# A change to a kernel

A Trainium2 kernel in Tile. Each change is traced through the code before it is run; then its result is given, and at the end why.

## The inputs

From the reference program:

~~~python
D_MODEL = 1024
BATCH = 1
SEQ = 512
DEPTH = 2
BLOCK_Q = 128
EPS = 1e-6
NEG_INF = -1e30
ROPE_THETA = 10000.0
MLA_HEADS = 8
MLA_Q_RANK = 256
MLA_KV_RANK = 128
MLA_NOPE = 64
MLA_ROPE = 32
MLA_QK = MLA_NOPE + MLA_ROPE
MLA_V = 64
SB_HEADS = 8
SB_DIM = 64
SB_WIDTH = SB_HEADS * SB_DIM
FOX_HEADS = 16
FOX_DIM = 64
FOX_WIDTH = FOX_HEADS * FOX_DIM
D_FF = ((8 * D_MODEL // 3 + 255) // 256) * 256
EVEN_IN = MLA_Q_RANK + MLA_KV_RANK + MLA_ROPE + 3 * SB_WIDTH
EVEN_OUT = MLA_HEADS * MLA_V + SB_WIDTH
ODD_IN = 3 * FOX_WIDTH + FOX_HEADS
ODD_OUT = FOX_WIDTH
DEPTH_2 = 1
N_MEM = 256
MLSTM_HEADS = 4
MLSTM_HEAD_DIM = D_MODEL // MLSTM_HEADS
MLSTM_DIM = MLSTM_HEADS * MLSTM_HEAD_DIM
MLSTM_CHUNK = 128
CONV_WIDTH = 4
SGU_GROUPS = 8
SGU_GROUP_DIM = D_MODEL // SGU_GROUPS
SGU_DIM = SGU_GROUPS * SGU_GROUP_DIM
SGU_CHUNK = 128
N_BRANCH = 2
IN_WIDTHS = (2 * MLSTM_DIM, MLSTM_DIM, MLSTM_DIM, MLSTM_HEADS, MLSTM_HEADS, SGU_DIM, SGU_DIM, N_BRANCH * D_MODEL)
def setup_inputs(seed=0):
    out = dict(first_inputs(seed))
    for name, value in second_inputs(seed + 1).items():
        if name != "x":
            out[name + "_2"] = value
    return out
def setup_inputs(seed=0):
    import zlib
    import numpy as np
    out = dict(_drawn_inputs(seed))
    spreads = {}
    factors = {'l0_mla_q_a_norm': 3.482,
     'l0_mla_q_norm': 2.677,
     'l0_mla_k_norm': 2.927,
     'norm_mix_g_2': 4.083,
     'b_gate_2': 8.0,
     'conv_b_2': 35.214,
     'mh_norm_g_2': 8.0,
     'sgu_norm_g_2': 5.923,
     'b_s_2': 5.2,
     'norm_x_g_2': 8.0,
     'norm_mem_g_2': 8.0,
     'norm_moe_g_2': 3.078,
     'b_rg_2': 29.988,
     'b_re_2': 19.912,
     'norm_f_g_2': 7.947}
    for name, (base, spread) in spreads.items():
        noise = np.random.default_rng([zlib.crc32(name.encode()), seed]).standard_normal(out[name].shape)
        drawn = base * np.exp(spread * noise) if base else spread * noise
        out[name] = __import__('jax').numpy.asarray(drawn.astype(out[name].dtype))
    for name, factor in factors.items():
        out[name] = (out[name] * factor).astype(out[name].dtype)
    return out
~~~

## The kernel

This version passes the check below. Parts that the changes do not touch are left out, as marked.

~~~python
from contextlib import ExitStack
import concourse.bass as bass
import concourse.tile as tile
from concourse import mybir
F32 = mybir.dt.float32
F32R = mybir.dt.float32r
BF = mybir.dt.bfloat16
I32 = mybir.dt.int32
U32 = mybir.dt.uint32
AF = mybir.ActivationFunctionType
ALU = mybir.AluOpType
AX = mybir.AxisListType
PSUM = bass.MemoryType.PSUM
D = 1024
# ... lines 15 to 22 left out
class K:
    def __init__(self, ctx, tc, a, o):
# ... lines 25 to 29 left out
        self.tmp = self.wstack.enter_context(tc.tile_pool(name="tmp", bufs=2))
        self.act = self.wstack.enter_context(tc.tile_pool(name="act", bufs=1))
        self.wp = self.wstack.enter_context(tc.tile_pool(name="wp", bufs=1))
        self.ps = e(tc.tile_pool(name="ps", bufs=4, space=PSUM))
# ... lines 34 to 48 left out
    def table(self, name):
        self.tc.keep_in_program_order(self.nc.scalar.preload_act_table_set(name))
    def at(self):
        return self.pa.tile([128, 512], F32, name="at", tag="at")
    def mm(self):
        return self.ps.tile([128, 512], F32, name="mm", tag="mm")
# ... lines 55 to 88 left out
        mt(ps, ahi, bhi, start=start, stop=False)
        mt(ps, ahi, blo, start=False, stop=False)
        mt(ps, alo, bhi, start=False, stop=stop)
    def ws(self, *args, **kw):
        for _ in self.ws_steps(*args, **kw):
            pass
    def ws_steps(self, src, nk, C, hT, evac, N=512):
        nj = C // 128
        ps = [None] * nj
        for piece in self.wload(src, nk, C):
# ... lines 99 to 108 left out
        for _ in self.ts_steps(*args, **kw):
            pass
    def ts_steps(self, src, nk, C, hT, evac, nt=4, first=False, last=False, whole=False, bank=None):
        ps = [None] * nt
# ... lines 113 to 121 left out
        for size in sizes:
            group = [kk for _ in range(size) for kk in next(pieces)]
            for t in range(nt):
                if group[0][0] == 0:
                    ps[t] = (bank or self.mm)()
                for k, hi, lo in group:
                    ah, al = hT(k)
                    sl = slice(t * 128, (t + 1) * 128)
# ... lines 130 to 135 left out
    def rstd(self, out, ss, n, act=False):
        nc = self.nc
        w = ss.shape[-1]
        P = ss.shape[0]
        v = self.tmp.tile([128, 8], F32, name="rs_v", tag="rs_v")[:P, :w]
        r = self.tmp.tile([128, 8], F32, name="rs_r", tag="rs_r")[:P, :w]
        q = self.tmp.tile([128, 8], F32, name="rs_q", tag="rs_q")[:P, :w]
        tt = nc.vector.tensor_tensor
        nc.vector.tensor_scalar(v, ss, 1.0 / n, EPS, op0=ALU.mult, op1=ALU.add)
        if act:
            nc.scalar.activation(r, v, AF.Ln)
            nc.scalar.activation(r, r, AF.Exp, scale=-0.5)
        else:
            nc.vector.tensor_scalar(r.bitcast(I32), v.bitcast(I32), -0.5, 1597463007.0, op0=ALU.mult, op1=ALU.add)
        for i in range(1 if act else 3):
            if w == 1:
                nc.vector.scalar_tensor_tensor(q, r, v, r, op0=ALU.mult, op1=ALU.mult)
            else:
                tt(out=q, in0=r, in1=r, op=ALU.mult)
                tt(out=q, in0=q, in1=v, op=ALU.mult)
            nc.vector.tensor_scalar(q, q, -0.5, 1.5, op0=ALU.mult, op1=ALU.add)
            tt(out=out if act or i == 2 else r, in0=r, in1=q, op=ALU.mult)
    def bcast(self, src, n, name, pool=None, tag=None, eng=None, bufs=1):
        t = (pool or self.tmp).tile([128, n], F32, name=name, tag=tag or name, bufs=bufs)
        (eng or self.nc.gpsimd).dma_start(t[:], bass.AP(tensor=src.tensor, offset=src.offset, ap=[[0, 128], [1, n]]))
        return t
    def norm_tile(self, src, gb, n=D, act=True):
        nc = self.nc
        xn = self.tmp.tile([128, D], F32, name="xn", tag="xn")[:, :n]
        ss = self.tmp.tile([128, 1], F32, name="ss", tag="ss", bufs=4)
        nc.scalar.activation(xn, src, AF.Square, accum_out=ss[:])
        rs = self.tmp.tile([128, 1], F32, name="rs", tag="rs", bufs=4)
# ... lines 168 to 170 left out
    def split_out(self, ps, hi, lo):
        self.nc.scalar.copy(hi, ps)
        self.nc.vector.tensor_tensor(out=lo, in0=ps, in1=hi.bitcast(F32), op=ALU.subtract)
# ... lines 174 to 193 left out
    def ffn(self, g, wgu, wdn):
        nc = self.nc
        gb = self.bcast(g, D, "gb")
        with self.tc.tile_pool(name="ff", bufs=1) as fp:
# ... lines 198 to 208 left out
            hT = self.norm_T(gb)
            for (b0, b1) in ((0, 6), (6, 11)):
                hs = []
                for b in range(b0, b1):
# ... lines 213 to 225 left out
                    if b == 0:
                        ps = [self.mm() for _ in range(4)]
                        for t in range(2):
                            sl = slice(t * 256, (t + 1) * 256)
                            for j in range(4):
                                js = slice(j * 128, (j + 1) * 128)
                                for k in range(8):
                                    bh, bl = hT(k)
                                    self.mm3(ps[j][:, sl], w0[k][0][:, js], w0[k][1][:, js], bh[:, sl], bl[:, sl], k == 0, k == 7)
                                if t == 1:
                                    evac(j, ps[j])
                    else:
                        self.ws(wgu[b], 8, 512, hT, evac)
                nk = 2 * (b1 - b0)
                for half in range(2):
                    def evac2(t, ps):
                        xs = self.x[:, t, half * 512:(half + 1) * 512]
                        nc.vector.tensor_tensor(out=xs, in0=xs, in1=ps[:], op=ALU.add)
                    self.ts(wdn[half][:, 2 * b0:2 * b1, :], nk, 512, lambda k: (hs[k][0][:], hs[k][1][:]), evac2, last=b0 > 0 and half == 1)
# ... lines 245 to 249 left out
    def attn_steps(self, pool, pairs):
        nc = self.nc
        po = {}
        def logits(s):
# ... lines 254 to 257 left out
            for h in range(2):
# ... lines 259 to 265 left out
                nc.scalar.activation(p[:, :n], ps[:, :n], AF.Exp, bias=nm[:], accum_out=l[:])
                nc.vector.reciprocal(l[:], l[:])
                nc.vector.tensor_scalar(p[:, :n], p[:, :n], l[:], None, op0=ALU.mult)
                out.append(p)
            return out
        def turn(s, ps):
            i = s % 4
            out = []
            for h, p in enumerate(ps):
# ... lines 275 to 280 left out
                out.append(pT)
            return out
        def values(s, pTs):
            v, ohi, olo = pairs[s // 4][3:]
            i = s % 4
            if i == 0:
                po[s // 4] = self.mm()
            o = po[s // 4]
            for h, pT in enumerate(pTs):
                for b in range(i + 1):
                    nc.tensor.matmul(o[h * 64:(h + 1) * 64, i * 128:(i + 1) * 128], v(h, b), pT[:, b * 128:(b + 1) * 128], start=b == 0, stop=b == i)
            if i == 3:
                self.split_out(o[:], ohi, olo)
        n = 4 * len(pairs)
        p = logits(0)
        for s in range(n):
            yield s
            pn = logits(s + 1) if s + 1 < n else None
            yield s
            pT = turn(s, p)
            yield s
            values(s, pT)
            p = pn
    def sb_head(self, pool, q, k, v, po):
        nc = self.nc
        sps = {}
        for kb in (3, 2, 1, 0):
            n = 512 - kb * 128
            z = self.mm()
# ... lines 310 to 325 left out
    def sincos(self, pool, pos, keep):
# ... lines 327 to 332 left out
        for i, f in enumerate(INV_FREQ):
# ... lines 334 to 377 left out
    def even_(self):
        nc, a, tc = self.nc, self.a, self.tc
        ex = tc.tile_pool
        hT = self.norm_T(self.bcast(a["l0_attn_norm"], D, "gb"), act=False)
# ... lines 382 to 391 left out
        self.table("natural_log_exp_and_others")
        with ex(name="e_act", bufs=1) as ea:
# ... lines 394 to 399 left out
            with ex(name="e_pre", bufs=1) as ep:
                qag = self.bcast(a["l0_mla_q_a_norm"], 256, "qag", ep)
                kvg = self.bcast(a["l0_mla_kv_a_norm"], 128, "kvg", ep)
                qg = self.bcast(a["l0_mla_q_norm"], 96, "qg", ep)
                kg = self.bcast(a["l0_mla_k_norm"], 96, "kg", ep)
# ... lines 405 to 413 left out
                def ev_a(t, ps):
# ... lines 415 to 418 left out
                    scr = ep.tile([128, 32], F32, name="scr", tag="scr", bufs=2)
                    nc.scalar.activation(scr[:], pj[:, 384:], AF.Square, accum_out=krs[:, t:t + 1])
                    nc.vector.tensor_tensor(out=krr[:, t, 64:], in0=pj[:, 384:], in1=kg[:, 64:], op=ALU.mult)
                    self.rope(ep, krr[:, t:t + 1, :], t, 1)
                self.ts(a["w_a"], 8, 416, hT, ev_a, first=True)
# ... lines 424 to 429 left out
                self.ws(a["w_sbk"], 8, 512, hT, lambda j, ps: self.copy(j, sk[:, j, :], ps[:]))
                for g in range(2):
                    def ev_uq(t, ps):
                        x = ep.tile([128, 4, 96], F32, name="qtm", tag="qtm", bufs=3)
                        sc = ep.tile([128, 4, 96], F32, name="qsc", tag="qsc", bufs=2)
                        ss = ep.tile([128, 4], F32, name="ss4", tag="ss4", bufs=2)
                        p3 = ps[:, :384].rearrange("p (h d) -> p h d", d=96)
                        nc.scalar.activation(sc[:], p3, AF.Square)
                        nc.scalar.copy(x[:], p3)
                        nc.vector.tensor_reduce(out=ss[:], in_=sc[:], op=ALU.add, axis=AX.X)
                        self.rstd(ss[:], ss[:], 96, True)
                        nc.gpsimd.tensor_tensor(out=x[:], in0=x[:], in1=qg[:, None, :].to_broadcast([128, 4, 96]), op=ALU.mult)
                        self.rope(ep, x[:], t, 4)
                        nc.vector.tensor_tensor(out=x[:], in0=x[:], in1=ss[:, :, None].to_broadcast([128, 4, 96]), op=ALU.mult)
                        self.heads_T(x, 4, 96, mq[:, 4 * g:4 * g + 4], t)
                    uq = self.ts_steps(a["w_uq"][g], 2, 384, lambda k: (cqh[:, k], cql[:, k]), ev_uq, bank=self.at)
                    def ev_kv(t, ps):
                        x = ep.tile([128, 4, 96], F32, name="ktm", tag="qtm", bufs=3)
                        sc = ep.tile([128, 4, 96], F32, name="ksc", tag="qsc", bufs=2)
                        ss = ep.tile([128, 4], F32, name="ss4", tag="ss4", bufs=2)
                        p3 = ps[:, :256].rearrange("p (h d) -> p h d", d=64)
                        nc.scalar.activation(sc[:, :, :64], p3, AF.Square)
                        nc.scalar.copy(x[:, :, :64], p3)
                        nc.vector.tensor_copy(mv[:, t, g * 256:(g + 1) * 256], ps[:, 256:])
                        nc.vector.tensor_reduce(out=ss[:], in_=sc[:, :, :64], op=ALU.add, axis=AX.X)
                        nc.vector.tensor_scalar(ss[:], ss[:], krs[:, t:t + 1], None, op0=ALU.add)
                        self.rstd(ss[:], ss[:], 96, True)
                        nc.gpsimd.tensor_tensor(out=x[:, :, :64], in0=x[:, :, :64], in1=kg[:, None, :64].to_broadcast([128, 4, 64]), op=ALU.mult)
                        nc.vector.tensor_tensor(out=x[:, :, :64], in0=x[:, :, :64], in1=ss[:, :, None].to_broadcast([128, 4, 64]), op=ALU.mult)
                        nc.gpsimd.tensor_tensor(out=x[:, :, 64:], in0=krr[:, t:t + 1, 64:].to_broadcast([128, 4, 32]), in1=ss[:, :, None].to_broadcast([128, 4, 32]), op=ALU.mult)
                        self.heads_T(x, 4, 96, mk[:, 4 * g:4 * g + 4], t)
                    ukv = self.ts_steps(a["w_ukv"][g], 1, 512, lambda k: (ckh[:, k], ckl[:, k]), ev_kv, bank=self.at)
                    if g == 0:
                        fill = self.ws_steps(a["w_sbq"], 8, 512, hT, ev_sq)
                    else:
                        fill = self.ts_steps(a["w_sbv"], 8, 512, hT, lambda t, ps: self.copy(t, sv[:, t, :], ps[:]))
                    for steps in (uq, ukv, fill):
                        for _ in steps:
                            pass
            ohi, olo = self.new_T()
            with ex(name="e_at", bufs=1) as ep:
# ... lines 471 to 473 left out
                steps = self.attn_steps(ep, pairs)
                for pr in range(4):
                    for s in steps:
                        if s == 4 * pr + 3:
                            break
                    po = self.mm()
# ... lines 480 to 482 left out
                    self.split_out(po[:], ohi[:, 4 + pr], olo[:, 4 + pr])
                for s in steps:
                    pass
        self.out_proj(a["l0_w_o"], [ohi[:, k] for k in range(8)], [olo[:, k] for k in range(8)])
    def odd(self):
        nc, a, tc = self.nc, self.a, self.tc
        self.table("natural_log_exp_and_others")
        hT = self.norm_T(self.bcast(a["l1_attn_norm"], D, "gb"))
        with tc.tile_pool(name="o_act", bufs=1) as oa:
            v = oa.tile([128, 4, D], F32, name="fv")
# ... lines 493 to 501 left out
            for b in range(2):
# ... lines 503 to 506 left out
                tm.append(t)
            def vproj(b, **kw):
                return self.ts_steps(a["w_fv"][b], 8, 512, hT, lambda t, ps: self.copy(t, v[:, t, b * 512:(b + 1) * 512], ps[:]), **kw)
            for _ in vproj(0, first=True):
                pass
            with tc.tile_pool(name="o_f", bufs=1) as of:
# ... lines 513 to 531 left out
                self.ws(a["w_f"], 8, 128, hT, ev_f)
# ... lines 533 to 536 left out
            with tc.tile_pool(name="o_at", bufs=1) as ep:
                qk = {}
                def proj(b):
                    for n in "qk":
                        qk[n, b] = ep.tile([128, 4, 512], F32, name="f" + n, tag="f" + n, bufs=2)
                    def ev(t, ps):
                        x = tm[t % 2]
                        ss = ep.tile([128, 8], F32, name="ss8", tag="ss8", bufs=2)
                        p3 = ps[:].rearrange("p (h d) -> p h d", d=64)
                        nc.scalar.activation(x[:, :, :64], p3, AF.Square)
                        nc.vector.tensor_reduce(out=ss[:], in_=x[:, :, :64], op=ALU.add, axis=AX.X)
                        self.rstd(ss[:], ss[:], 64, True)
                        nc.vector.tensor_tensor(out=x[:, :, :64], in0=p3, in1=ss[:, :, None].to_broadcast([128, 8, 64]), op=ALU.mult)
                        hs = slice(b * 4, b * 4 + 4)
                        nc.gpsimd.tensor_copy(x[:, 0:4, 64:65], dec[:, t, hs][:, :, None])
                        nc.gpsimd.tensor_copy(x[:, 4:8, 65:66], ndec[:, t, hs][:, :, None])
                        for i, (n, gg) in enumerate((("q", gq), ("k", gk))):
# ... lines 554 to 562 left out
                    return self.ts_steps(a["w_fqk"][b], 8, 512, hT, ev, whole=True)
# ... lines 564 to 569 left out
                for _ in proj(0):
# ... lines 571 to 578 left out
    def mixer(self):
        nc, a, tc = self.nc, self.a, self.tc
        g = nc.gpsimd
        tt = nc.vector.tensor_tensor
        stt = nc.vector.scalar_tensor_tensor
        self.table("natural_log_exp_and_others")
        hT = self.norm_T(self.bcast(a["m_norm_mix"], D, "gb"))
        with tc.tile_pool(name="m_act", bufs=1) as ma:
# ... lines 587 to 589 left out
            vb = ma.tile([128, 4, D], F32, name="vb")
# ... lines 591 to 604 left out
            for blk in range(2):
                self.ts(a["m_w_v"][blk], 8, 512, hT, lambda t, ps: self.copy(t, v[:, t, 2 * blk:2 * blk + 2, :256], ps[:].rearrange("p (h d) -> p h d", d=256)), first=blk == 0)
            with tc.tile_pool(name="m_if", bufs=1) as mi:
# ... lines 608 to 614 left out
                rs = mi.tile([4, 512], F32, name="reset")
# ... lines 616 to 621 left out
                g.memset(rs[:], 1.0)
                g.memset(rs[:].rearrange("p (c t) -> p c t", t=128)[:, :, 0:1], 0.0)
# ... lines 624 to 629 left out
                def ev_if(j, ps):
# ... lines 631 to 637 left out
                    nc.vector.tensor_tensor_scan(b[:], rs[:], z[:], 0.0, op0=ALU.mult, op1=ALU.add)
                    tt(out=R[0:4, :], in0=ig[:], in1=b[:], op=ALU.subtract)
                    for c in range(4):
                        sl = slice(c * 128, (c + 1) * 128)
                        e = slice(c * 128 + 127, c * 128 + 128)
                        nc.vector.tensor_tensor_scan(G[:, sl], zero[:, sl], R[0:4, sl], m[:, c:c + 1], op0=ALU.add, op1=ALU.max)
                        tt(out=m[:, c + 1:c + 2], in0=b[:, e], in1=G[:, e], op=ALU.add)
                    for c in range(4):
                        sl = slice(c * 128, (c + 1) * 128)
                        e = slice(c * 128 + 127, c * 128 + 128)
                        nG = mi.tile([4, 1], F32, name="nG", tag="nG", bufs=2)
                        nc.vector.tensor_scalar(nG[:], G[:, e], -1.0, None, op0=ALU.mult)
                        nc.scalar.activation(R[32:36, sl], G[:, sl], AF.Exp, bias=m[:, c:c + 1], scale=-1.0)
                        nc.scalar.activation(R[96:100, sl], R[0:4, sl], AF.Exp, bias=nG[:])
# ... lines 652 to 664 left out
                self.ws(a["m_w_if"], 8, 128, hT, ev_if)
            self.table("exp_and_others")
            mw = tc.tile_pool(name="m_w", bufs=1)
            self.mark("m.conv")
            with mw as mp:
                def conv(dst, blk):
                    def ev(j, ps):
                        T = blk * 4 + j
                        f = T % 8
                        ac = mp.tile([128, 512], F32, name="ac", tag="ac", bufs=2)
# ... lines 675 to 677 left out
                        th = mp.tile([128, 512], F32, name="th", tag="th", bufs=2)
                        nc.scalar.activation(th[:], ac[:], AF.Tanh)
                        stt(dst[:, :, f, :], th[:].rearrange("p (c t) -> p c t", t=128), 1.0, ac[:].rearrange("p (c t) -> p c t", t=128), op0=ALU.add, op1=ALU.mult)
                    self.ws(a["m_w_qk"][blk], 8, 512, hT, ev)
# ... lines 682 to 684 left out
                mhg = self.bcast(a["m_mh_norm"], D, "gb2", mp)
                nc.vector.tensor_scalar(mhg[:], mhg[:], 0.25, None, op0=ALU.mult)
                for c in range(4):
                    num = mp.tile([128, 4, 257], F32, name="num", tag="num", bufs=1)
                    ss = mp.tile([128, 4], F32, name="mss", tag="mss", bufs=2)
                    for h in range(4):
# ... lines 691 to 693 left out
                        E = mp.tile([128, 128], F32, name="E", tag="E", bufs=3)
# ... lines 695 to 709 left out
                        if c < 3:
# ... lines 711 to 713 left out
                            kw = mp.tile([128, 256], F32, name="kw", tag="kw", bufs=2)
# ... lines 715 to 722 left out
                        sq = mp.tile([128, 256], F32, name="msq", tag="kw", bufs=2)
                        nc.scalar.activation(sq[:], num[:, h, :256], AF.Square, accum_out=ss[:, h:h + 1])
                    r = mp.tile([128, 4], F32, name="mr", tag="mr", bufs=2)
                    r2 = mp.tile([128, 4], F32, name="mr2", tag="mr2", bufs=2)
# ... lines 727 to 731 left out
                    tt(out=ss[:], in0=ss[:], in1=r2[:], op=ALU.mult)
                    self.rstd(r2[:], ss[:], 256)
# ... lines 734 to 737 left out
                def gelu2(x, ps, th):
                    nc.scalar.copy(x, ps)
                    nc.scalar.activation(th, ps, AF.Square)
# ... lines 741 to 745 left out
                for blk in range(2):
                    def ev_sv(t, ps):
                        th = mp.tile([128, 512], F32, name="th", tag="th", bufs=2)
                        gelu2(vb[:, t, blk * 512:(blk + 1) * 512], ps[:], th[:])
                    self.ts(a["m_w_sv"][blk], 8, 512, hT, ev_sv)
                self.mark("m.sgu")
                sgg = self.bcast(a["m_sgu_norm"], D, "gb")
                for t in range(4):
                    xs = vb[:, t, :]
                    sc = self.tmp.tile([128, D], F32, name="xn", tag="xn")
                    s1 = mp.tile([128, 1], F32, name="sgs", tag="sgs", bufs=2)
                    s2 = mp.tile([128, 1], F32, name="sgr", tag="sgr", bufs=2)
                    nc.scalar.activation(sc[:], xs, AF.Square, scale=0.5, accum_out=s1[:])
                    self.rstd(s2[:], s1[:], D)
                    nc.vector.tensor_scalar(s2[:], s2[:], 0.5, None, op0=ALU.mult)
                    stt(xs, xs, s2[:], sgg[:], op0=ALU.mult, op1=ALU.mult)
                wsT = mp.tile([128, 8, 128], F32, name="wsT", tag="num", bufs=1)
# ... lines 763 to 766 left out
                mk = mp.tile([128, 128], F32, name="keep", tag="E", bufs=3)
# ... lines 768 to 775 left out
                for blk in range(2):
                    def ev_u(t, ps):
                        th = mp.tile([128, 512], F32, name="th", tag="th", bufs=2)
                        x = mp.tile([128, 512], F32, name="ux", tag="ac", bufs=2)
# ... lines 780 to 782 left out
                    self.ts(a["m_w_u"][blk], 8, 512, hT, ev_u)
                def gate(w, dst, bias, after=None):
                    for blk in range(2):
                        if bias is not None:
                            gb = self.bcast(bias[blk * 512:(blk + 1) * 512], 512, *(("gb2", mp) if blk else ("gb",)))
                        def ev(t, ps):
                            th = mp.tile([128, 512], F32, name="th", tag="th", bufs=2)
# ... lines 790 to 798 left out
                        self.ts(w[blk], 8, 512, hT, ev, last=after is not None)
# ... lines 800 to 804 left out
                for blk, old in enumerate(("kT", "va")):
# ... lines 806 to 811 left out
            self.cross_mem(ma.tile([128, 2, D], F32, name="mem", tag="C"))
            self.out_proj(a["m_w_out"], *[[yT[k // 4][:, i, k % 4] for k in range(8)] for i in range(2)])
    def cross_mem(self, mem):
        nc, a = self.nc, self.a
        self.table("natural_log_exp_and_others")
# ... lines 817 to 821 left out
        gm = self.bcast(a["x_norm_mem"], D, "gb2", xm)
# ... lines 823 to 825 left out
    def cross(self, n1, n2, n3):
        nc, a, tc = self.nc, self.a, self.tc
        tt = nc.vector.tensor_tensor
        with tc.tile_pool(name="x_act", bufs=1) as xa:
            kT = xa.tile([128, 8, 256], F32, name="xkT")
            v = xa.tile([128, 2, D], F32, name="xv")
# ... lines 832 to 838 left out
            self.pieces, self.rings, self.next_piece = [], [], 0
# ... lines 840 to 842 left out
            self.ring(n1, "ring1", side="right")
            self.mark("x.q")
            hT = self.norm_T(self.bcast(a["x_norm_x"], D, "gb"))
            for b in range(2):
                self.ws(a["x_w_q"][b], 8, 512, hT, lambda j, ps: self.copy(j, qT[:, 4 * b + j, :], ps[:]))
            ohi, olo = self.new_T()
            self.mark("x.attn")
            def logits(s):
# ... lines 851 to 857 left out
                p = xa.tile([128, 256], F32, name="xp", tag="xp", bufs=5)
                l = xa.tile([128, 1], F32, name="xl", tag="xl", bufs=4)
                nc.scalar.activation(p[:], ps[:, :256], AF.Exp, bias=nm[:], scale=0.0625, accum_out=l[:])
# ... lines 861 to 863 left out
            def values(s, p):
                h, i = s // 4, s % 4
                if i == 0:
                    po[h] = [self.mm(), self.mm()]
# ... lines 868 to 870 left out
                pT = xa.tile([128, 256], F32, name="xpT", tag="xp", bufs=5)
# ... lines 872 to 875 left out
                if i == 3:
                    for d in range(2):
                        self.split_out(po[h][d][:], ohi[:, 2 * h + d], olo[:, 2 * h + d])
            po = {}
            p = [logits(0)]
            for s in range(16):
                if s < 15:
                    p.append(logits(s + 1))
                values(s, p[s])
        self.ring(n2, "ring2", side="right")
        self.out_proj(a["x_w_o"], [ohi[:, k] for k in range(8)], [olo[:, k] for k in range(8)])
    def piece(self):
        i = self.next_piece
        if i >= len(self.order):
            return
        self.next_piece += 1
        i %= self.total
        for n, pool in self.rings:
            if i < n:
                break
            i -= n
        t = pool.tile([128, 2, D], F32, name="ring", tag="ring", bufs=n)
        p, r = self.order[self.next_piece - 1]
        src = self.a["e_w13"][p, r] if r < 8 else self.a["e_w2"][p, r - 8]
        self.nc.sync.dma_start(t[:].rearrange("p a b -> p (a b)"), src.rearrange("p a b -> p (a b)") if r < 8 else src.rearrange("p f h c -> p (f h c)"))
        self.pieces.append(t)
    def expert_regs(self, j):
        sl = lambda b: self.regs[0:1, b:b + 16][:, bass.ds(j, 1)]
        sp = [mybir.EngineType.SP]
        return (self.nc.values_load(sl(1), engines=sp, min_val=0, max_val=15),
                self.nc.values_load(sl(17), engines=sp, min_val=0, max_val=1))
    def load_one(self, t, reg, r):
        if r < 4:
            s = self.a["e_w13"][bass.ds(reg[0], 1), 2 * r:2 * r + 2, :, bass.ds(reg[1], 1), :].rearrange("a k p b f -> p (a k b) f")
# ... lines 910 to 918 stand in the diff
            self.piece()
    def moe(self, out):
        nc, a, tc = self.nc, self.a, self.tc
        g = nc.gpsimd
        tt = nc.vector.tensor_tensor
        stt = nc.vector.scalar_tensor_tensor
        ts = nc.vector.tensor_scalar
        red = nc.vector.tensor_reduce
        e = self.ctx.enter_context
        T, E = 64, 32
        ma = e(tc.tile_pool(name="moe_a", bufs=1, side="right"))
        code = ma.tile([128, 4, E], F32, name="code")
        gate = ma.tile([128, 4, E // 2, 3], F32, name="gate")
        ohb = ma.tile([128, 16, E + 1], BF, name="ohb")
        regs = ma.tile([128, 49], I32, name="regs")
# ... lines 934 to 941 left out
        slot = ma.tile([128, 4, E], F32, name="slot")
# ... lines 943 to 945 left out
        def gather(sel, early=False):
            xe = []
            def rows(ps, k0, ts_, flat=False):
                for k in range(2):
                    ks = slice((k0 + k) * 128, (k0 + k + 1) * 128)
# ... lines 951 to 954 left out
            if early:
                for k0 in (0, 2):
                    first.append(self.at())
                    rows(first[-1], k0, (0, 1), True)
                yield xe
            for k0 in range(0, 8, 2):
# ... lines 961 to 966 left out
                xe.append(xp.tile([128, 2, 256], F32, name="xe", tag="xe", bufs=4))
                for k in range(2):
                    o, col = ps[:, k * 256:(k + 1) * 256], gc[:, k0 + k:k0 + k + 1]
                    if k0 % 4:
                        ts(xe[-1][:, k, :], o, col, None, op0=ALU.mult)
                    else:
                        nc.scalar.mul(xe[-1][:, k, :], o, col)
                yield xe
        with tc.tile_pool(name="moe_r", bufs=1, side="right") as mr:
            def T_(shape, name, dt=F32):
                return mr.tile(shape, dt, name=name)
            bias = self.bcast(a["e_b"], 36, "e_bias", mr)
# ... lines 979 to 981 left out
            rs = T_([128, 4], "rs")
# ... lines 983 to 991 left out
            for t in range(4):
                xt = self.x[:, t, :]
                ss = mr.tile([128, 1], F32, name="ss", tag="ss", bufs=4)
                hT = mr.tile([128, 8, 128], F32, name="rhT", tag="rhT", bufs=2)
                for k0 in (0, 4):
# ... lines 997 to 999 left out
                    self.copy(k0 // 4 if t < 2 else 0, hT[:, k0:k0 + 4, :], pt[:].rearrange("p (k c) -> p k c", c=128))
                nc.scalar.activation(sel[:].rearrange("p t a s -> p (t a s)"), xt, AF.Square, accum_out=ss[:])
                self.rstd(rs[:, t:t + 1], ss[:], D, True)
                ps = self.at()
                for k in range(8):
                    nc.tensor.matmul(ps[:, :36], hT[:, k, :], wr[:, k, :], start=k == 0, stop=k == 7)
                stt(L[:, t, :], ps[:, :36], rs[:, t:t + 1], bias[:], op0=ALU.mult, op1=ALU.add)
            self.wstack.close()
            hx = e(tc.tile_pool(name="moe_h", bufs=1, reuse_waits="tile"))
            xp = e(tc.tile_pool(name="moe_x", bufs=1, reuse_waits="tile"))
            hs = [[hx.tile([128, D], F32R, name=f"h{n}{t}") for n in "hl"] for t in range(4)]
            for t in range(4):
                xt, (hh, hl) = self.x[:, t, :], hs[t]
                nc.scalar.copy(hh[:], xt)
                g.tensor_tensor(out=hl[:], in0=xt, in1=hh[:].bitcast(F32), op=ALU.subtract)
            self.ring(self.n3, "ring3")
# ... lines 1016 to 1037 left out
            with tc.high_priority(offset=200):
                steps = gather(lambda t: sel[:, t].rearrange("p a s -> p (a s)"), True)
                for r in (slice(0, 2), slice(2, 4)):
                    choose(r)
                    pr = self.mm()
# ... lines 1043 to 1048 left out
                    xe = next(steps)
# ... lines 1050 to 1063 left out
            tt(out=dn[:], in0=dn[:], in1=rs[:], op=ALU.mult)
            tt(out=e2[:], in0=e2[:], in1=rs[:], op=ALU.mult)
# ... lines 1066 to 1068 left out
            nc.vector.tensor_copy(gate[:, :, :, 2], bc(rs, E // 2))
# ... lines 1070 to 1073 left out
        self.table("silu_and_others")
        mp = e(tc.tile_pool(name="moe_w", bufs=1, side="right", reuse_waits="tile"))
        self.mp, self.xp = mp, xp
        def hidden(pg, pu, gs, r):
            sg = mp.tile([128, 512], F32, name="sg", tag="sgm", bufs=1)
# ... lines 1079 to 1081 left out
        def turn(sg):
            pt = self.mm()
            for f in range(4):
                pe.transpose(pt[:, f * 128:(f + 1) * 128], sg[:, f * 128:(f + 1) * 128], self.ident[:])
            hT = mp.tile([128, 4, 128], F32, name="hT", tag="hT", bufs=1)
            nc.scalar.copy(hT[:].rearrange("p f s -> p (f s)"), pt[:])
            return hT
        def scatter(sel, cols, n):
            pt = self.tr()
            for t in range(4):
                pe.transpose(pt[:, t * 128:(t + 1) * 128], sel(t).bitcast(F32), self.ident[:])
            sT = mp.tile([128, 512], F32R, name="sT", tag="sT", bufs=2)
            nc.scalar.copy(sT[:], pt[:])
            pc = self.tr()
            for t in range(4):
                pe.matmul(pc[:, :n], sel(t).bitcast(F32), cols(t), start=t == 0, stop=t == 3)
            gs = mp.tile([128, 3], F32, name="gs", tag="gs", bufs=2)
            nc.vector.tensor_copy(gs[:, :n], pc[:, :n])
            return sT, gs
# ... lines 1101 to 1118 stand in the diff
            pr_ = mp.tile([128, 4, E], F32, name="pr_j", tag="pr_j", bufs=1)
            cj = mp.tile([128, 4], F32, name="c_j", tag="c_j", bufs=1)
            gj = mp.tile([128, 4, 2], F32, name="g_j", tag="g_j", bufs=1)
            o3 = oh[:, None, :E].to_broadcast([128, 4, E])
            tt(out=pr_[:], in0=code[:], in1=o3, op=ALU.mult)
            red(out=cj[:], in_=pr_[:], op=ALU.add, axis=AX.X)
            ts(cj[:], cj[:], oh[:, E:E + 1], None, op0=ALU.subtract)
            for t in range(4):
                tt(out=pr_[:, t].rearrange("p (a b) -> p a b", b=2), in0=gate[:, t, :, 0:2], in1=oh[:, :E].rearrange("p (a b) -> p a b", b=2), op=ALU.mult)
            red(out=gj[:, :, 0], in_=pr_[:], op=ALU.add, axis=AX.X)
            nc.vector.tensor_copy(gj[:, :, 1], gate[:, :, 0, 2])
            sel = ma.tile([128, 4, 128], F32R, name="sel_j", tag="sel", bufs=1)
            tt(out=sel[:], in0=cj[:, :, None].to_broadcast([128, 4, 128]), in1=io[:, None, :].to_broadcast([128, 4, 128]), op=ALU.is_equal)
            xe = []
            for i in range(2):
                xs = mp.tile([128, 512], F32, name="xs_j", tag=("yh", "yl")[i], bufs=1)
                ps = self.at()
                sl = slice(i * 512, (i + 1) * 512)
                for t in range(4):
                    pe.matmul(ps[:], sel[:, t, :], hs[t][0][:, sl], start=t == 0, stop=False)
                    pe.matmul(ps[:], sel[:, t, :], hs[t][1][:, sl], start=False, stop=t == 3)
                self.copy(i, xs[:], ps[:])
                pt = self.tr()
                for k in range(4):
                    pe.transpose(pt[:, k * 128:(k + 1) * 128], xs[:, k * 128:(k + 1) * 128], self.ident[:])
                k4 = slice(4 * i, 4 * i + 4)
                xe.append(xp.tile([128, 4, 128], F32, name="xe_j", tag="xe", bufs=4))
                tt(out=xe[i][:], in0=pt[:].rearrange("p (k s) -> p k s", s=128), in1=gc[:, k4, None].to_broadcast([128, 4, 128]), op=ALU.mult)
            return (xe,) + scatter(lambda t: sel[:, t, :], lambda t: gj[:, t, :], 2)
        def block(rows, weights):
            xe, sT, gs = rows
            pg, pu = self.mm(), self.mm()
            for k in range(0, 8, 2):
                w = weights(k // 2)
                for kk in range(2):
                    for o, c in ((pg, 0), (pu, 512)):
                        pe.matmul(o[:], xe[k // 4][:, k % 4 + kk, :], w[:, kk, c:c + 512], start=k + kk == 0, stop=k + kk == 7)
            sg = hidden(pg, pu, gs[:, 0:1], gs[:, 1:2])
            hT = turn(sg)
            ys = []
            for i in range(2):
                py = self.mm()
                w = weights(4 + i)[:].rearrange("p a (b c) -> p (a b) c", c=512)
                for f in range(4):
                    pe.matmul(py[:], hT[:, f, :], w[:, f], start=f == 0, stop=f == 3)
                ys.append(split_y(i, py))
            return sT, ys
        def split():
            h = E // 2
            w = mp.tile([128, 4, E], F32, name="sp_w", tag="sgm", bufs=1)
            few = mp.tile([128, 2, h], F32, name="sp_q", tag="pr_j", bufs=1)
# ... lines 1170 to 1183 left out
            w2 = w[:, :, :h]
            stt(w2, s1, 1.0, few[:, 0:1].to_broadcast([128, 4, h]), op0=ALU.is_ge, op1=ALU.mult)
            tt(out=s1, in0=s1, in1=w2, op=ALU.add)
            ts(w2, s2, 1.0, 64.0, op0=ALU.is_ge, op1=ALU.mult)
            ts(w[:, :, h:], s2, 64.0, -128.0, op0=ALU.is_gt, op1=ALU.mult)
            tt(out=s2, in0=s2, in1=w2, op=ALU.add)
            tt(out=s2, in0=s2, in1=w[:, :, h:], op=ALU.add)
        def further():
            q = xp.tile([128, 16, E], F32, name="ov_q", tag="xe", bufs=4)[:]
            tmp = mp.tile([128, 5, E], F32, name="ov", tag="pr_j", bufs=1)[:]
# ... lines 1194 to 1217 left out
        def take():
            w = self.pieces.pop(0)
            return w
# ... lines 1221 to 1228 left out
        def pair(P, sel):
            sT, gs = scatter(lambda t: sel[:, t, P % 2], lambda t: gate[:, t, P, :], 3)
            if P < 2:
                nc.vector.tensor_copy(gs[T:, 0:1], gs[T:, 1:2])
            else:
                ts(gs[:, 1:2], gs[:, 1:2], gs[:, 0:1], second[:, P:P + 1], op0=ALU.subtract, op1=ALU.mult)
                tt(out=gs[:, 0:1], in0=gs[:, 0:1], in1=gs[:, 1:2], op=ALU.add)
            return sT, gs
        def parts(P):
            if P < 2:
                return [(0, T, slice(0, 1)), (T, T, slice(1, 2))]
            x = nc.values_load(regs[0:1, 33 + P:34 + P], engines=[mybir.EngineType.PE], min_val=0, max_val=1)
            return [(0, 32, bass.ds(x, 1)), (32, 32, slice(0, 1)), (64, 64, slice(1, 2))]
        last = iter(())
        def over():
            ws = [self.place() for _ in range(2)]
            n_over = nc.values_load(regs[0:1, 0:1], min_val=0, max_val=15)
            with tc.For_i(0, n_over, 1) as j:
                reg = self.expert_regs(j)
# ... lines 1248 to 1254 stand in the diff
                self.final(out)
            self.mark(f"moe{Q}.{pr}")
            runs = parts(P)
            pg, pu = self.mm(), self.mm()
            for k in range(8):
                next(last, None)
                w = take()
                for o, c in ((pg, 0), (pu, 512)):
                    for s0, n, h in runs:
                        pe.matmul(o[s0:s0 + n, :], xe[k // 2][:, k % 2, 128 * pr + s0:128 * pr + s0 + n], w[:, h, c:c + 512], start=k == 0, stop=k == 7)
                self.piece()
                if not pr and k in (0, 2, 4):
                    next(steps, None)
                if P == 0 and k == 6:
# ... lines 1269 to 1274 stand in the diff
            if pr and Q < 7:
                next(steps)
            if P < 15:
                cols = pair(P + 1, sel)
            if P == 0:
                split()
# ... lines 1281 to 1298 stand in the diff
        over()
    def place(self):
        n, pool = self.rings[0]
        return pool.tile([128, 2, D], F32, name="ring", tag="ring", bufs=n)
    def final(self, out):
        nc, mp = self.nc, self.mp
# ... lines 1305 to 1326 stand in the diff
                    nc.scalar.mul(o, o, rs[:, t:t + 1])
                else:
                    nc.vector.tensor_scalar(o, o, rs[:, t:t + 1], None, op0=ALU.mult)
                (nc.sync if t % 2 else nc.scalar).dma_start(self.o_out[t], o)
    def out_proj(self, w, hi, lo):
        self.mark("out_proj")
        for half in range(2):
            def ev(t, ps):
                xs = self.x[:, t, half * 512:(half + 1) * 512]
                self.nc.vector.tensor_tensor(out=xs, in0=xs, in1=ps[:], op=ALU.add)
            self.ts(w[half], 8, 512, lambda k: (hi[k], lo[k]), ev, last=half == 1)
TWO_PI = 6.283185307179586
PI_LO = 3.1415925
ROUND = 12582912.0
CW = [6.28125, 0.0019350051879882812, 3.0199159819e-07]
INV_FREQ = [1.0, 0.5623413324356079, 0.3162277638912201, 0.17782793939113617, 0.10000000149011612, 0.05623413249850273,
            0.03162277489900589, 0.017782794311642647, 0.009999999776482582, 0.005623413249850273, 0.003162277629598975,
            0.0017782794311642647, 0.0010000000474974513, 0.000562341301701963, 0.0003162277571391314, 0.00017782794020604342]
def pack(i):
    import numpy as np
    w = {}
    def blk(m, c):
        k, f = m.shape
        return np.ascontiguousarray(m.reshape(k // 128, 128, f // c, c).transpose(2, 1, 0, 3))
# ... lines 1351 to 1356 left out
    u = i["l0_mla_w_kv_up"].reshape(128, 2, 4, 2, 64).transpose(0, 1, 3, 2, 4).reshape(128, 1024)
    w["w_ukv"] = blk(u, 512)
    for l in ("l0", "l1"):
        g, u = i[l + "_w_gate"], i[l + "_w_up"]
        gu = np.stack([g.reshape(1024, 11, 256), u.reshape(1024, 11, 256)], 2).reshape(1024, 11 * 512)
# ... lines 1362 to 1368 left out
    z = np.zeros((1024, 28), np.float32)
    w["m_w_if"] = blk(np.concatenate([win[:, 4096:4100], z, win[:, 4100:4104], np.zeros((1024, 92), np.float32)], 1), 128)[0]
# ... lines 1371 to 1374 left out
    w["m_conv_w"] = np.ascontiguousarray(i["conv_w_2"][0].reshape(4, 16, 128).transpose(2, 1, 0))
    w["m_conv_b"] = np.ascontiguousarray(i["conv_b_2"][0].reshape(16, 128).T)
    w["m_w_sT"] = np.ascontiguousarray(i["w_s_2"][0].transpose(2, 0, 1))
    w["m_b_sT"] = np.ascontiguousarray(i["b_s_2"][0].T)
    w["m_b_if"] = np.ascontiguousarray(i["b_if_2"])
    w["m_b_gate"] = np.ascontiguousarray(i["b_gate_2"])
    w["m_norm_mix"] = np.ascontiguousarray(i["norm_mix_g_2"])
    w["m_mh_norm"] = np.ascontiguousarray(i["mh_norm_g_2"])
    w["m_sgu_norm"] = np.ascontiguousarray(i["sgu_norm_g_2"])
    w["x_w_q"] = blk(i["w_xq_2"][0], 512)
    w["x_w_k"] = blk(i["w_xkv_2"][0][:, :1024], 512)
    w["x_w_v"] = blk(i["w_xkv_2"][0][:, 1024:], 512)
    w["x_w_o"] = blk(i["w_xo_2"][0], 512)
    w["x_mem"] = np.ascontiguousarray(i["mem_2"])
    w["x_norm_x"] = np.ascontiguousarray(i["norm_x_g_2"])
    w["x_norm_mem"] = np.ascontiguousarray(i["norm_mem_g_2"])
    w["e_norm_c"] = np.ascontiguousarray(i["norm_moe_g_2"].reshape(8, 128).T)
    w["norm_f"] = np.ascontiguousarray(i["norm_f_g_2"])
    w["e_b"] = np.concatenate([i["b_rg_2"][0], i["b_re_2"][0]])
# ... lines 1394 to 1401 stand in the diff
    w["w_f"] = blk(np.pad(win[:, 3072:], ((0, 0), (0, 112))), 128)[0]
    for n in ("l1_fox_f_bias", "l1_fox_q_norm", "l1_fox_k_norm", "x", "positions", "l0_attn_norm", "l0_mla_q_a_norm", "l0_mla_kv_a_norm", "l0_mla_q_norm", "l0_mla_k_norm", "l0_ffn_norm", "l1_attn_norm", "l1_ffn_norm"):
        w[n] = np.ascontiguousarray(i[n])
    return w
def build(ctx, tc, a, out):
    k = K(ctx, tc, a, out)
    nc = tc.nc
    x3 = a["x"][0].rearrange("(t p) d -> p t d", p=128)
    for t in range(4):
        nc.sync.dma_start(k.x[:, t, :], x3[:, t, :])
    k.even()
    k.ffn(a["l0_ffn_norm"], a["l0_w_gu"], a["l0_w_dn"])
    k.odd()
    k.ffn(a["l1_ffn_norm"], a["l1_w_gu"], a["l1_w_dn"])
    k.mixer()
    k.cross(7, 1, 8)
    k.moe(out)
def kernel(**inputs):
    import numpy as np
    import concourse.bacc as bacc
    from concourse.bass_utils import run_bass_kernel_spmd
    arrays = pack({n: np.asarray(v) for n, v in inputs.items()})
    nc = bacc.Bacc("TRN2", target_bir_lowering=False, num_devices=1)
    a = {n: nc.dram_tensor(n, v.shape, mybir.dt.from_np(v.dtype), kind="ExternalInput").ap() for n, v in arrays.items()}
    out = nc.dram_tensor("out", (1, S, D), F32, kind="ExternalOutput").ap()
# ... lines 1427 to 1430 left out
~~~

## The check

Each version is built for the chip and then run in the instruction-level simulator with its race detector on. The run must end, and the outputs must be finite and agree with the reference within bounds. A version can fail by a data race, a semaphore race, a deadlock, NaN or inf, wrong values, a read of memory that it has not written, or a refusal by the build. The simulator fills memory that was never written with NaN and refuses most reads of bytes that still belong to an earlier tile. Tile gives a tile its slot at its first write; tiles of one tag take their slots in the order in which the code first writes them, while other ready work may be reordered; a deadlock over slots is found when the kernel is built. The race detector takes semaphore waits and drains, with what follows from them, as order. Queue order serves between TensorE's matmuls and transposes, except in the row-tile case below; on another engine it does not order a compute instruction's write after an earlier compute instruction's read, whatever the distance. It also counts as data races, when nothing orders them, two engines on one PSUM bank and 32-partition quadrant, reads included; two matmuls from different row tiles of one tiling mode into one bank and quadrant; and two Pool instructions in which different Q7 cores both read or both write the same 16 partitions, the cores being counted from each operand's start partition. A wait on an engine's compute instruction covers its earlier compute instructions. Most reads of SBUF or PSUM bytes last written under another tensor's name are refused, padding included.

## Change 1, to the kernel above

~~~diff
--- before.py
+++ after.py
@@ -910,9 +910,9 @@
             self.nc.sync.dma_start(t[:], s)
         else:
             t4 = t[:].rearrange("p a (b c) -> p (a b) c", c=512)
-            for f in range(2):
-                s = self.a["e_w2"][bass.ds(reg[0], 1), 2 * (r - 4) + f, :, :, bass.ds(reg[1], 1), :].rearrange("a p f b c -> p (a f b) c")
-                self.nc.sync.dma_start(t4[:, 2 * f:2 * f + 2], s)
+            for q in range(2):
+                s = self.a["e_w2"][bass.ds(reg[0], 1), 2 * (r - 4) + q, :, :, bass.ds(reg[1], 1), :].rearrange("a p f b c -> p (a f b) c")
+                self.nc.sync.dma_start(t4[:, :, q * 256:(q + 1) * 256], s)
     def ring(self, n, name, **kw):
         self.rings.append((n, self.ctx.enter_context(self.tc.tile_pool(name=name, bufs=1, **kw))))
         for i in range(n):
@@ -1101,18 +1101,21 @@
         def split_y(i, py):
             y = [mp.tile([128, 512], F32R, name=f"y{n}{i}", tag=f"y{n}" if i == 0 else t, bufs=1) for n, t in (("h", "hT"), ("l", "sgm"))]
             self.split_out(py[:], y[0][:], y[1][:])
-            return y
-        def combine(sT, ys, i0=0):
-            for i, (yh, yl) in enumerate(ys, i0):
-                sl = slice(i * 512, (i + 1) * 512)
+            return slice(i * 512, (i + 1) * 512), y[0][:], y[1][:]
+        def quarters(y):
+            sl, yh, yl = y
+            return [(slice(sl.start + c, sl.start + c + 256), yh[:, c:c + 256], yl[:, c:c + 256]) for c in (0, 256)]
+        def combine(sT, ys):
+            for sl, yh, yl in ys:
                 for t in range(4):
                     ps = self.tr()
+                    o = ps[:, :sl.stop - sl.start]
                     s_ = sT[:, t * 128:(t + 1) * 128]
-                    pe.matmul(ps[:], s_, yh[:], start=True, stop=False)
-                    pe.matmul(ps[:], s_, yl[:], start=False, stop=True)
+                    pe.matmul(o, s_, yh, start=True, stop=False)
+                    pe.matmul(o, s_, yl, start=False, stop=True)
                     xs = self.x[:, t, sl]
-                    tt(out=xs, in0=xs, in1=ps[:], op=ALU.add)
-                    yield
+                    tt(out=xs, in0=xs, in1=o, op=ALU.add)
+                    yield t, sl
         def block_rows(j):
             oh = mp.tile([128, E + 1], F32, name="oh_j", tag="oh_j", bufs=1)
             nc.vector.tensor_copy(oh[:, None, :], ohb[:, bass.ds(j, 1), :])
@@ -1248,7 +1251,8 @@
                 def dynamic(r):
                     self.load_one(ws[r % 2], reg, r)
                     return ws[r % 2]
-                self.finish(combine(*block(block_rows(j), dynamic)))
+                sT, ys = block(block_rows(j), dynamic)
+                self.finish(combine(sT, ys[:1] + quarters(ys[1])), 0)
         for P in range(16):
             Q, pr = P // 2, P % 2
             if P == 15:
@@ -1269,6 +1273,8 @@
                     cols = pair(0, sel)
             sT, gs = cols
             sg = hidden(pg, pu, gs[:, 0:1], gs[:, 2:3])
+            if P == 15:
+                self.table("natural_log_exp_and_others")
             if pr and Q < 7:
                 xe = next(steps)
             hT = turn(sg)
@@ -1281,18 +1287,26 @@
             if not pr and Q < 7:
                 sel, steps = quad(Q + 1)
             ys = []
-            for i in range(2):
-                py = self.mm()
-                for f0 in (0, 2):
-                    w = take()[:].rearrange("p f (h c) -> p f h c", c=512)
-                    for f in range(2):
-                        for s0, n, h in runs:
-                            pe.matmul(py[s0:s0 + n, :], hT[:, f0 + f, s0:s0 + n], w[:, f, h], start=f0 + f == 0, stop=f0 + f == 3)
-                    self.piece()
-                ys.append(split_y(i, py))
-                if P == 15:
-                    self.finish(combine(sT, ys[i:], i), i)
-            last = combine(sT, ys)
+            for q in range(4):
+                i, c = q // 2, slice(q % 2 * 256, q % 2 * 256 + 256)
+                if q % 2 == 0:
+                    py = self.mm()
+                w = take()[:].rearrange("p a (b h c) -> p (a b) h c", h=2, c=256)
+                for f in range(4):
+                    for s0, n, h in runs:
+                        pe.matmul(py[s0:s0 + n, c], hT[:, f, s0:s0 + n], w[:, f, h], start=f == 0, stop=f == 3)
+                self.piece()
+                if P == 15 and q > 1:
+                    if q == 2:
+                        y = [xp.tile([128, 512], F32R, name=f"y{n}x", tag="xe", bufs=4) for n in "hl"]
+                    yc = slice(i * 512 + c.start, i * 512 + c.stop), y[0][:, c], y[1][:, c]
+                    self.split_out(py[:, c], yc[1], yc[2])
+                    self.finish(combine(sT, [yc]), q - 1)
+                elif q % 2:
+                    ys.append(split_y(i, py))
+                    if P == 15:
+                        self.finish(combine(sT, ys), 0)
+            last = combine(sT, ys) if P < 15 else iter(())
             if P == 1:
                 further()
         self.mark("moe.over")
@@ -1305,22 +1319,22 @@
         rows = [self.place(), self.place()]
         self.o_rows = [rows[t // 2][:, t % 2] for t in range(4)]
         self.o_out = out[0].rearrange("(t p) d -> t p d", p=128)
-        self.o_gb = [self.bcast(self.a["norm_f"][i * 512:(i + 1) * 512], 512, "fgb", self.xp, "xe", bufs=4) for i in range(2)]
-        self.o_ss = mp.tile([128, 2, 4], F32, name="fss")
+        self.o_gb = self.bcast(self.a["norm_f"], D, "ring", self.rings[0][1], "ring", bufs=self.rings[0][0])
+        self.o_ss = mp.tile([128, 3, 4], F32, name="fss")
         self.tmp = mp
-    def finish(self, steps, i0=0):
+    def finish(self, steps, i):
         nc, ss = self.nc, self.o_ss
-        for n, _ in enumerate(steps):
-            i, t = i0 + n // 4, n % 4
-            sl = slice(i * 512, (i + 1) * 512)
+        for n, (t, sl) in enumerate(steps):
+            i += n in (4, 8)
             xs = self.x[:, t, sl]
-            scr = self.mp.tile([128, 512], F32, name="fscr", tag="sgm", bufs=1)
-            nc.scalar.activation(scr[:], xs, AF.Square, accum_out=ss[:, i, t:t + 1])
-            nc.gpsimd.tensor_tensor(out=self.o_rows[t][:, sl], in0=xs, in1=self.o_gb[i][:], op=ALU.mult)
-        if i == 1:
+            scr = self.xp.tile([128, 512], F32, name="fscr", tag="xe", bufs=4)
+            nc.scalar.activation(scr[:, :sl.stop - sl.start], xs, AF.Square, accum_out=ss[:, i, t:t + 1])
+            nc.gpsimd.tensor_tensor(out=self.o_rows[t][:, sl], in0=xs, in1=self.o_gb[:, sl], op=ALU.mult)
+        if i == 2:
             rs = self.mp.tile([128, 4], F32, name="frs", tag="frs", bufs=1)
             nc.vector.tensor_tensor(out=rs[:], in0=ss[:, 0], in1=ss[:, 1], op=ALU.add)
-            self.rstd(rs[:], rs[:], D)
+            nc.vector.tensor_tensor(out=rs[:], in0=rs[:], in1=ss[:, 2], op=ALU.add)
+            self.rstd(rs[:], rs[:], D, True)
             for t in range(4):
                 o = self.o_rows[t]
                 if t == 1:
@@ -1394,8 +1408,8 @@
     w["e_w_r"] = blk(np.concatenate([i["w_rg_2"][0], i["w_re_2"][0]], 1), 36)[0]
     w13 = np.stack([i["w1_2"][0], i["w3_2"][0]], 2).reshape(16, 2, 8, 128, 1024)
     w["e_w13"] = np.ascontiguousarray(w13.transpose(0, 2, 3, 1, 4))
-    w2 = i["w2_2"][0].reshape(16, 2, 2, 2, 128, 2, 512)
-    w["e_w2"] = np.ascontiguousarray(w2.transpose(0, 5, 2, 4, 3, 1, 6)).reshape(16, 4, 128, 2, 2, 512)
+    w2 = i["w2_2"][0].reshape(16, 2, 4, 128, 4, 256)
+    w["e_w2"] = np.ascontiguousarray(w2.transpose(0, 4, 3, 2, 1, 5))
     win = i["l1_w_in"]
     w["w_fqk"] = blk(np.stack([win[:, :1024].reshape(1024, 4, 256), win[:, 1024:2048].reshape(1024, 4, 256)], 2).reshape(1024, 2048), 512)
     w["w_fv"] = blk(win[:, 2048:3072], 512)
~~~

### Trace

1. Hunks in order.
   - `load_one`: two DMAs per w2 tile now write `t4[:, :, q*256:(q+1)*256]`.
   - `split_y`, `quarters`, `combine`: y becomes (slice, hi, lo), PSUM width follows the slice, and the yield carries `t, sl`.
   - `over`: `finish` gets half 0 plus two quarters, index 0.
   - P 15: a table preload after `hidden`.
   - Down projection: four q steps, `py` shared by two, new `yhx`/`ylx` on tag "xe".
   - `final`/`finish`: `o_gb` moves to tag "ring", `o_ss` becomes [128,3,4], `fscr` moves from "sgm" to "xe", rstd uses the Ln/Exp form.
   - `pack`: new e_w2 layout.

2. Packing. `reshape(16, 2, 4, 128, 4, 256)` gives (pair, b, f, p, q, c); the transpose gives (pair, q, p, f, b, c) = [16,4,128,4,2,256]. `piece` takes `e_w2[p, r - 8]`, a [128,4,2,256] block flattened to 2048, which equals 2·1024 of the ring tile. Row f·128+p is the hidden unit, and it matches `hT[:, f, :]` from `turn`. Column q·256+c is the output column.

3. Reader in the main loop. `"p a (b h c) -> p (a b) h c", h=2, c=256`: 1024 = 2·2·256, so b = 2 and f = 2a+b runs 0..3. `w[:, f, h]` is [128,1,256], against out `py[s0:s0+n, c]` of 256 columns. With q = 0,1 going to `i = 0` and q = 2,3 to `i = 1`, columns 0..255 and 256..511 of `py` receive the right output columns. Takes stay at four per P.

4. Reader in the dynamic path. For r = 4: indices 0 and 1; for r = 5: 2 and 3. The source is [1,128,4,1,256], rearranged to [128,4,256]; the destination is [128,4,256] in a [128,4,512] view. Both halves of every f are written before `block` reads `w[:, f]`. The layout agrees.

5. Does the second `start` in the bank damage the first quarter? For q = 0, all four f finish before q = 1 begins. At q = 1, f = 0, `start=True` clears written bits of the bank on the quadrants; the Trainium skill's PSUM page says the bits, not the data, are cleared. Columns 0..255 receive no further accumulation, so they keep their sums. The runs (0,32),(32,32),(64,64) or (0,64),(64,64) lie in separate quadrants with full K, so no run clears another's bits in mid-group and the row tile is one. `values` in the passing attention also closes several column groups in one bank before one whole-bank read, so the simulator's written-bits accept that reading.

6. P 15, q = 2: `split_out(py[:, c], ...)` reads the bank, then q = 3 writes it from TensorE. Is it a bank conflict? Both touch one tile, and Tile serializes two engines on one bank within a tensor, so q = 3's matmuls wait for both readers. Inside `split_out` the Vector subtract reads `hi`, which the Scalar copy writes, so their two PSUM reads are ordered by that dependency.

7. Tag "xe", 4 slots of 2 KiB. At P 15, the four tiles of Q 7 are last read at k = 7. Then come: `fscr` ×4 from `finish(..., 0)`, each freed once its Square is done; `yhx`, `ylx`; `fscr` ×4; the q = 3 writes into the same y tiles; `fscr` ×4. At most two slots are held by y, so two remain for scratch.
   Could a scratch tile wait on y while y waits on Scalar behind it? Slots come from a free pool, and each earlier scratch frees on its own Square, which needs only `x`; no cycle forms. In the loop, `xe_j` holds two and y uses hT/sgm/yh/yl, so again two are free. The two slots formerly held by `fgb` throughout are no longer held.
   Sizes: [128,512] F32R equals [128,2,256] F32, no growth.

8. Tag "ring". `cross(7, 1, 8)` gives rings[0] seven slots and a total of 16 tiles. Pieces number 16·12 = 192 = 12·16; the last seven in ring1 are 176..182. P 14 takes 168..179, P 15 takes 180..191, all already issued before `final`. `o_gb` is first written at once by its DMA and takes a slot freed by P 14; then two row tiles and two `ws`: five of seven. Pieces 180..182 are read at k = 0..2 of P 15, before the loop. No waiter feeds back on its own holder.
   `bcast` writes all 1024 columns of `o_gb`; `finish` reads `self.o_gb[:, sl]` inside these. The source `norm_f` was sliced in 512s from the same AP, so length D fits. Pool reads and writes only SBUF here, partition for partition.

9. `finish` counting. P 15 calls: (4 steps, i = 0) → ss row 0, columns 0..511; (4, i = 1) → 512..767; (4, i = 2) → 768..1023, then the output stage. Loop call: n = 0..3 row 0; n = 4 makes i = 1; n = 8 makes i = 2; 12 steps from `ys[:1] + quarters(ys[1])`, slices 512..768 and 768..1024. Every row of `ss` and every column of `o_rows` is rewritten before the loop's output stage, so the in-place scaling of the earlier output does not carry over. `t` arrives from the yield, after the add to `xs` was issued; the Square and the Pool multiply follow it by dependency.

10. `combine` for P < 15: eight yields, eight `next(last, None)` in the k loop, so y1 in "hT" and "sgm" is fully read in program order before the next `hidden` and `turn` write those tags. At P 15 `last` is `iter(())`, and `finish` has drained each generator. `hT` is still read at q = 2, 3 there, and no y tile claims its slot. Operands `o[:, :256]` with F32R `yh`, `yl` and `sT` stay one bank and legal.

11. rstd with `act=True`, out and ss both `rs`: `v` is formed first, Ln then Exp(-0.5·) go to `r`, and one Newton step writes `rs`. w = 4 takes the tensor_tensor path. It is the form used for the router, so accuracy holds. `fss` grows by a few bytes; a total cannot be formed, and growth is small.

12. Table question: after the preload of "natural_log_exp_and_others", the `over` loop calls `hidden` again, whose activation lines are left out. Would its function meet the wrong set? The Trainium skill's ScalarE page says a missing function silently gives garbage, but that a back-end pass puts a load before every activation needing one. The preload is thus a placement hint; each trip switches sets, costing time only. Nothing printed shows the pass skipped for this loop.

13. Weighing. No printed line yields a wrong index, unordered access or slot cycle. The riskiest new access is q = 3 writing the bank `split_out` reads at q = 2, closed by Tile's same-bank ordering on `py`; next is the table switch in the loop, closed by automatic loads. The forecast is a pass, with a small remainder for space and the hidden activation lines.

Verdict before the run: it passes the check (chance of passing: 83 in 100).

### Result

The version passed the check.

## Why change 1 passed

A near version deadlocked:

~~~text
DeadlockException: Deadlock detected!
Tile yh1_19587 (needed by I-19589, InstTensorCopy from kernel.py::172) is waiting for a slot of tag 'hT' of pool 'moe_w' (bufs=1); all of that tag's slots are held by hT_19515.
If the tiles on a line above must be live at the same time, raise bufs= for their tag or give some of them another tag.
  line 1443, in kernel: with tile.TileContext(nc) as tc, ExitStack() as ctx:
~~~

From that version to this one:

~~~diff
--- before.py
+++ after.py
@@ -1099,8 +1099,6 @@
             nc.vector.tensor_copy(gs[:, :n], pc[:, :n])
             return sT, gs
-        def new_y(i):
-            return [mp.tile([128, 512], F32R, name=f"y{n}{i}", tag=f"y{n}" if i == 0 else t, bufs=1) for n, t in (("h", "hT"), ("l", "sgm"))]
         def split_y(i, py):
-            y = new_y(i)
+            y = [mp.tile([128, 512], F32R, name=f"y{n}{i}", tag=f"y{n}" if i == 0 else t, bufs=1) for n, t in (("h", "hT"), ("l", "sgm"))]
             self.split_out(py[:], y[0][:], y[1][:])
             return slice(i * 512, (i + 1) * 512), y[0][:], y[1][:]
@@ -1301,5 +1299,5 @@
                 if P == 15 and q > 1:
                     if q == 2:
-                        y = new_y(1)
+                        y = [xp.tile([128, 512], F32R, name=f"y{n}x", tag="xe", bufs=4) for n in "hl"]
                     yc = slice(i * 512 + c.start, i * 512 + c.stop), y[0][:, c], y[1][:, c]
                     self.split_out(py[:, c], yc[1], yc[2])
~~~

The easiest place to break was the y pair at `P == 15`, `q == 2`. The near version took it with `new_y(1)`, whose high half has `tag="hT"` with `bufs=1` in pool `moe_w`. That one slot was held by the `hT` tile from `turn(sg)`, which the q loop reads in `hT[:, f, s0:s0 + n]` at q = 2 and again at q = 3. The first write of the y pair, the scalar copy in `split_out`, stands in the code before q = 3's matmuls. So `yh1` needs the slot before the last readers of `hT`, while q = 3's matmuls write the same `py` that `split_out` reads and come after it. The message names exactly this: `yh1_19587` waits for tag 'hT', held by `hT_19515`. The rule is in the message: a tile waits until a slot of its tag is released.

This version writes `tag="xe", bufs=4` in pool `xp`, so the pair does not need the slot of `hT`. At that point the last `xe` operands were read at k = 7, the pair takes two slots, and each `fscr` frees its slot after its Square. For P < 15, `split_y(1, py)` still uses tag 'hT', but only after q = 3's matmuls, the last readers of `hT`.

On a chip. No chip run of this version is shown, and a pass in the simulator leaves that open.

The trace in hindsight. The forecast was right. Step 7 decided it with the "xe" slot count, and step 10 with "no y tile claims its slot" for `hT` at q = 2 and 3 of P 15, which is the fault of the near version. That statement of step 10 holds because at P 15 the pair split at q = 1 has the tags "yh" and "yl", and the pair of q = 2 has the tag "xe". Steps 8 and 12 rested partly on left-out lines (the piece order, `hidden`'s activation); the result settles the piece order for the simulator. Step 11 left the space total unformed; the build accepted it.

To carry over. When a tile is split so that its first write moves ahead of later reads of another tile, check whether both share a tag with `bufs=1`: the new tile then waits for a slot that those later reads still hold.
